# A change to a kernel

A Trainium2 kernel in raw Bass. Each change is traced through the code before it is run; then its result is given, and at the end why.

## The inputs

From the reference program:

~~~python
D_MODEL = 1024
BATCH = 1
SEQ = 512
DEPTH = 1
DEC_BATCH = 8
DEC_SEQ = 1
PAST_LEN = 2048
PAGE_SIZE = 128
F32 = jnp.float32
EPS = 1e-6
N_META = 16
N_BRANCH = 4
BRANCH_W = D_MODEL // N_BRANCH
HA = 4
DVA = BRANCH_W // HA
DQA = DVA // 2
QBLK = 128
HB = 4
DKB = BRANCH_W // HB
DVB = BRANCH_W // HB
RET_CHUNK = 128
ROPE_BASE = 10000.0
WC = BRANCH_W
HC = 4
BWC = WC // HC
CONV_W = 4
LRU_C = 8.0
HD = 4
DVD = BRANCH_W // HD
DKD = DVD // 2
GLA_RANK = 16
GLA_TAU = 16.0
GLA_CHUNK = 16
N_GROUPS = 4
EXP_PER_GROUP = 4
N_EXPERTS = N_GROUPS * EXP_PER_GROUP
TOP_K_IN = 2
D_EXPERT = 256
SPLITS = (HA * 2 * DQA, HA * 2 * DQA, HA * DVA,
          HB * DKB, HB * DKB, HB * DVB, HB * DVB,
          WC, WC,
          HD * DKD, HD * DKD, HD * DVD, HD * DVD, GLA_RANK)
IN_W = sum(SPLITS)
kernel_name = 'hybrid_diffattn_retention_rglru_gla_hmoe_step'
~~~

The reference program's inputs, by name, type and shape:

~~~text
x_prompt: float32 [1, 512, 1024]
x_sample: float32 [8, 1, 1024]
cache_k_a: float32 [1, 160, 128, 4, 64]
cache_v_a: float32 [1, 160, 128, 4, 64]
state_ret: float32 [1, 8, 4, 64, 64]
state_lru_h: float32 [1, 8, 256]
state_lru_conv: float32 [1, 8, 3, 256]
state_gla: float32 [1, 8, 4, 32, 64]
page_table: int32 [8, 16]
meta: float32 [16, 1024]
norm1: float32 [1, 1024]
w_in: float32 [1, 1024, 3088]
qn: float32 [1, 32]
kn: float32 [1, 32]
lam: float32 [1, 4, 32]
an: float32 [1, 64]
rn: float32 [1, 64]
conv_w: float32 [1, 4, 256]
conv_b: float32 [1, 256]
lru_wa: float32 [1, 4, 64, 64]
lru_ba: float32 [1, 256]
lru_wx: float32 [1, 4, 64, 64]
lru_bx: float32 [1, 256]
lru_lam: float32 [1, 256]
gla_w2: float32 [1, 16, 128]
gla_b: float32 [1, 128]
gn: float32 [1, 64]
w_branch: float32 [1, 4, 256, 1024]
w_merge: float32 [1, 1024, 4096]
b_merge: float32 [1, 4096]
w_out: float32 [1, 1024, 1024]
norm2: float32 [1, 1024]
rg_w: float32 [1, 1024, 4]
rg_b: float32 [1, 4]
re_w: float32 [1, 1024, 16]
re_b: float32 [1, 16]
ex_w1: float32 [1, 16, 1024, 256]
ex_w3: float32 [1, 16, 1024, 256]
ex_w2: float32 [1, 16, 256, 1024]
~~~

## The kernel

This version passes the check below. Parts that the changes do not touch are left out, as marked.

~~~python
from contextlib import ExitStack
import concourse.bass as bass
from concourse import mybir
F32 = mybir.dt.float32
I32 = mybir.dt.int32
ALU = mybir.AluOpType
ACT = mybir.ActivationFunctionType
X = mybir.AxisListType.X
P = 128
DM = 1024
KT = DM // P
META, SEQ, DEC = 16, 512, 8
L = META + SEQ
T = L + DEC
HT = T // 2
N = SEQ + DEC
HN = N // 2
NB = 5
TAIL = L - 4 * P
H = 4
PAST, PAGE = 2048, 128
PAGES = PAST // PAGE
HALF = PAGES // 2
SLOTS = PAGES + 1
XT = L + 2 * DEC
NV = 2
GROUPS = 64 // NV
NE = 16
PAIRS = NE // 2
OVER = 8
ROWS = (NE + OVER) * P
RB = N // NB
WCH = 1280
RING = 6
EPS = 1e-6
LAM0 = 0.8 - 0.6
NEG = -1.0e30
C_ID, C_PERM, C_B32, C_B64, C_ONE = 0, 128, 256, 384, 512
C_SEL = 640
C_COS = C_SEL + 159
C_SIN = C_COS + T
C_DT = C_SIN + T
C_MASK = C_DT + H * L
C_DEC = C_MASK + 144
C_GAM = C_DEC + NB * H
C_NEW = C_GAM + 2
C_EPS = C_NEW + 1
C_LT = C_EPS + 1
C_IO = C_LT + P
C_W = C_IO + 16
V_N1, V_N2, V_QN, V_KN, V_AN, V_RN, V_GN = 0, 8, 16, 17, 18, 19, 20
V_CW, V_CB, V_BA, V_BX, V_LL, V_GB, V_BM, V_RB = 22, 30, 32, 34, 36, 38, 39, 71
V_LAM, V_ST = 91, 219
V_WA = V_ST + 64
V_WX = V_WA + 256
V_RW = V_WX + 256
V_DA = V_RW + 160
V_G2 = V_DA + 128
V_W = V_G2 + 128
PROJ = (["AQ0", "AQ1", "AK0", "AK1", "V0", "V1", "V2", "V3", "AMS0", "AMS1", "AMS2", "AMS3",
# ... lines 61 to 67 left out
AT = {name: i for i, name in enumerate(PROJ)}
UNIT0 = AT["BK0"]
CHUNKS = ["AQ0", "AQ1", "AK0", "AK1", "V0", "V1", "V2", "V3", "BQ0", "BQ1", "BK0", "BK1",
          "BG0", "BG1", "CX0", "CX1", "CG0", "CG1", "DQ", "DK", "DV0", "DV1", "DR0", "DR1"]
N_IN = len(CHUNKS)
MERGES = [f"G{n}{m}" for n in "BC" for m in range(KT)] + [f"GD{m}" for m in range(KT)] + [f"GA{m}" for m in range(KT)]
BR = {"A": 0, "B": 2, "C": 4, "D": 6}
CH = CHUNKS + MERGES + ["DP0", "DP1"] + [f"WO{m}" for m in range(KT)]
CAT = {name: i for i, name in enumerate(CH)}
def program(nc, w_in, w_mg, w_dp, w_out, w_13, w_2, x_d, n2_d, xT_d, const_d, vec_d, ret0_d, gla0_d, kc, vc, pt, o):
    with ExitStack() as ctx:
        def sb(name, cols, dt=F32):
            return ctx.enter_context(nc.sbuf_tensor(name, [P, cols], dt))
        def sem(name):
            return ctx.enter_context(nc.semaphore(name))
        def scratch(name, shape):
            return nc.dram_tensor(name, shape, F32, kind="Internal").ap()
# ... lines 85 to 87 left out
        scr_x = scratch("scr_x", (ROWS, DM))
# ... lines 89 to 91 left out
        xn = sb("xn", KT * T)
        ring = sb("ring", RING * WCH)
        sgd = sb("sgd", KT * N)
        qk = sb("qk", 8 * T)
# ... lines 96 to 100 left out
        vtok = sb("vtok", NB * 512)
        br = sb("br", 8 * N)
        kv = sb("kv", SLOTS * 256)
        tmp = sb("tmp", 4288)
        qb = sb("qb", 2144)
# ... lines 106 to 108 left out
        pts = ctx.enter_context(nc.sbuf_tensor("pts", [1, DEC * PAGES], I32))
        itab = ctx.enter_context(nc.sbuf_tensor("itab", [P, 10 + OVER + 1], I32))
        ps = ctx.enter_context(nc.psum_tensor("ps", [P, 8, 512], F32))
        def cc(at, n=1, rows=slice(0, P)):
            return cst[rows, at:at + n]
        def vv(at, n=1, rows=slice(0, P)):
            return vec[rows, at:at + n]
        def view(t, off, *dims):
            n = 1
            for d in dims:
                n *= d
            a = t[:, off:off + n]
            if len(dims) == 1:
                return a
            names = "abcd"[:len(dims)]
            return a.rearrange(f"p ({' '.join(names)}) -> p {' '.join(names)}", **dict(zip(names[1:], dims[1:])))
# ... lines 125 to 157 left out
        S = view(cst, C_DT, DEC, SLOTS, 8)
        W = view(cst, C_DT + 1088, DEC, SLOTS, 4)
# ... lines 160 to 167 left out
        das = sgt[0:16, 0:T]
        hres = [view(tmp, b * DM, DM)[0:RB] for b in range(4)] + [bg[0:RB, 0:DM]]
        tk = [view(xn, b * DM, DM)[0:RB] for b in range(4)] + [cg[0:RB, 0:DM]]
        tT = view(qk, 0, KT, N)
        n2row = dqk[0:RB, 0:DM]
        lg = view(ea, 0, NB, 20)
        rt = view(ea, 100, 20, NB, 4)
        f1, f2, sel, pos = [view(dr, 80 * i, NB, 4, 4) for i in range(4)]
        tot = view(dr, 320, NB, NE)
        ecnt, eov, eend, edel = [view(dr, 400 + 16 * i, NE) for i in range(4)]
        ecmp = view(dr, 464, OVER, NE)
        pos_f, tab_f = view(dr, 600, 10), view(dr, 610, OVER + 1)
        w13b = [view(kv, 0, KT, 512), view(br, 0, KT, 512)]
        w2b = [view(sgd, 0, 2, DM), view(sgd, 2048, 2, DM)]
        xe = [view(ring, DM * i, DM) for i in range(2)]
        xeT = [view(ring, 2 * DM + DM * i, KT, P) for i in range(2)]
        yb = [view(ring, 4 * DM + DM * i, 2, 512) for i in range(2)]
        si = [view(ring, 6 * DM + 256 * i, 256) for i in range(2)]
        hm = [view(ring, 6 * DM + 512 + 256 * i, 256) for i in range(2)]
        hT = [view(cx, 256 * i, 2, P) for i in range(2)]
        y1 = [view(kv, b * DM, DM)[0:RB] for b in range(4)] + [view(xn, 0, DM)[0:RB]]
        y2 = [view(br, b * DM, DM)[0:RB] for b in range(4)] + [view(xn, DM, DM)[0:RB]]
        w_ld = [sem(f"w_ld{i}") for i in range(RING)]
        ld_x, ld_c, ld_v, ld_pt, ld_g0 = sem("ld_x"), sem("ld_c"), sem("ld_v"), sem("ld_pt"), sem("ld_g0")
        ld_rs, ld_q = sem("ld_rs"), sem("ld_q")
        x_sq = sem("x_sq")
        xms, xsd, xn_ok = sem("xms"), sem("xsd"), sem("xn_ok")
        pj, pj_free = sem("pj"), sem("pj_free")
# ... lines 196 to 208 left out
        s_mx, s_mxt, s_mx1, s_mxm, s_sub, s_exp, s_sum, s_tot, s_w = [sem(f"smp{i}") for i in range(9)]
        a_raw, a_osq = sem("a_raw"), sem("a_osq")
        la_z, la_e, la_m, s_dv = sem("la_z"), sem("la_e"), sem("la_m"), sem("s_dv")
        vb_ld = [sem("vb_ld0"), sem("vb_ld1")]
        vb_s0, g_scan, g_st, g_p, g_mm = sem("vb_s0"), sem("g_scan"), sem("g_st"), sem("g_p"), sem("g_mm")
        d_raw, d_sq = sem("d_raw"), sem("d_sq")
        wo, wo_free, ld_x2 = sem("wo"), sem("wo_free"), sem("ld_x2")
        wo_rd = [sem("wo_rd0"), sem("wo_rd1")]
        ld_n2, h_sq, n2_sd, t_ok = sem("ld_n2"), sem("h_sq"), sem("n2_sd"), sem("t_ok")
        tt_t, tt_a, tt_d, lgm = sem("tt_t"), sem("tt_a"), sem("tt_d"), sem("lgm")
        r1, r2, sel_ok, rank_ok, idx_ok = sem("r1"), sem("r2"), sem("sel_ok"), sem("rank_ok"), sem("idx_ok")
        zero_ok, zeroed, xs_ok = sem("zero_ok"), sem("zeroed"), sem("xs_ok")
        m_w13, m_w2 = [sem("m_w13_0"), sem("m_w13_1")], [sem("m_w2_0"), sem("m_w2_1")]
        m_xe, m_yst = [sem("m_xe0"), sem("m_xe1")], [sem("m_yst0"), sem("m_yst1")]
        m_t, m_tev, m_h1, m_si, m_h = sem("m_t"), sem("m_tev"), sem("m_h1"), sem("m_si"), sem("m_h")
        m_ht, m_htev, m_y, m_ya, m_yd = sem("m_ht"), sem("m_htev"), sem("m_y"), sem("m_ya"), sem("m_yd")
        o_go, o_ld, o_t, o_tev, o_h1 = sem("o_go"), sem("o_ld"), sem("o_t"), sem("o_tev"), sem("o_h1")
        o_si, o_h, o_ht, o_htev, o_y, o_ya, o_yd, o_st = [sem(f"o_{k}") for k in ("si", "h", "ht", "htev", "y", "ya", "yd", "st")]
        yg, y_ok = [sem(f"yg{b}") for b in range(NB)], sem("y_ok")
        dch, ach, pch, outs = sem("dch"), sem("ach"), sem("pch"), sem("outs")
        y_out = sem("y_out")
        kv0, ea_ok, rst_out, rs_out = sem("kv0"), sem("ea_ok"), sem("rst_out"), sem("rs_out")
        k_out, par, lam_e, c_st = sem("k_out"), sem("par"), sem("lam_e"), sem("c_st")
        block = ctx.enter_context(nc.Block())
        def on_rows(idx):
            return bass.IndirectOffsetOnAxis(ap=idx, axis=0)
        class Chain:
            def __init__(self, eng, s):
                self.eng, self.s, self.n = eng, s, 0
            def __call__(self, ins):
                self.n += 1
                ins.then_inc(self.s, 1)
                self.eng.wait_ge(self.s, self.n)
        def bank2(pair, w, base=0):
            return ps[:, 2 * pair + base:2 * pair + base + 2, 0:w]
        def fold(a, w):
            return a.rearrange("p (a b) -> p a b", a=2)
        POOL_OUTS = 4
        @block.sync
        def _(sp):
            def reader_done(c):
                name = CH[c]
                if name in MERGES and name[1] != "D":
                    sp.wait_ge(pj, AT["P" + name[1:]] + 1)
                elif name.startswith("DP"):
                    sp.wait_ge(pj, AT[f"PD{4 * int(name[2]) + 3}"] + 1)
                elif name.startswith("WO"):
                    sp.wait_ge(wo_rd[int(name[2])], 1)
                else:
                    sp.wait_ge(pj, AT[name] + 1)
            def chunk(c):
                name = CH[c]
# ... lines 261 to 270 left out
                s = c % RING
                sp.dma_start(ring[:, s * WCH:s * WCH + n], src).then_inc(w_ld[s], 16)
            def cache(j):
                b, half, is_v = j % 16 // 2, j % 2, j // 16
                if j >= 2:
                    i = j - 2
                    sp.wait_ge(*((k_used, i + 1) if i < 16 else (v_used, i - 15)))
                if j == 0:
                    sp.wait_ge(ld_pt, 16)
# ... lines 280 to 292 left out
            def values(j):
                if j >= 2:
                    sp.wait_ge(g_p, j - 1)
                    sp.wait_ge(g_st, j - 1)
                else:
                    sp.wait_ge(s_dv, 16)
                    sp.wait_ge(br_ok, 2)
                for h in range(H):
                    src = scr_dv[h * 64 + j * NV:h * 64 + (j + 1) * NV, :]
                    sp.dma_start(vb[32 * h:32 * h + 32, j % 2, :, :], src.partition_broadcast(32))\
                      .then_inc(vb_ld[j % 2], 16)
# ... lines 304 to 342 left out
            for j in range(2, GROUPS):
                while c < min(CAT["GA0"] + (j - 2) // 4 + 4, len(CH)):
                    chunk(c)
                    c += 1
                values(j)
            while c < len(CH):
                chunk(c)
                c += 1
            sp.wait_ge(g_mm, GROUPS)
            for b in range(NB):
                sp.dma_start(hres[b], x_d[b * RB:(b + 1) * RB, :]).then_inc(ld_x2, 16)
            sp.dma_start(n2row, n2_d.partition_broadcast(RB).rearrange("p a n -> p (a n)")).then_inc(ld_n2, 16)
            sp.wait_ge(br_ok, 4)
            sp.dma_start(w13b[0], w_13[0]).then_inc(m_w13[0], 16)
            sp.wait_ge(pj, len(PROJ))
            sp.dma_start(w13b[1], w_13[1]).then_inc(m_w13[1], 16)
            sp.wait_ge(mg_used, 4 * KT)
            for i in range(2):
                sp.dma_start(w2b[i], w_2[i]).then_inc(m_w2[i], 16)
            sp.wait_ge(xs_ok, 16 * 2 * NB)
            for i in range(2):
                sp.dma_start(xe[i], scr_x[i * P:(i + 1) * P, :]).then_inc(m_xe[i], 16)
            with sp.Fori(1, PAIRS) as q:
                for s in range(2):
                    i = q * 2 + s
                    sp.wait_ge(m_h1, i - 1)
                    sp.dma_start(w13b[s], w_13[bass.ds(i, 1), :, :, :].rearrange("a p k n -> (a p) k n")).then_inc(m_w13[s], 16)
                    sp.wait_ge(m_t, i - 1)
                    sp.dma_start(xe[s], scr_x[bass.ds(i * P, P), :]).then_inc(m_xe[s], 16)
                    sp.wait_ge(m_y, i - 1)
                    sp.dma_start(w2b[s], w_2[bass.ds(i, 1), :, :, :].rearrange("a p k n -> (a p) k n")).then_inc(m_w2[s], 16)
            sp.wait_ge(idx_ok, 1)
            n_over = sp.value_load(itab[0:1, 10 + OVER:11 + OVER], min_val=0, max_val=OVER)
            with sp.If(n_over > 0):
                sp.wait_ge(m_h1, NE)
                sp.wait_ge(m_y, NE)
                sp.wait_ge(m_t, NE)
                with sp.Fori(0, n_over) as i:
                    sp.wait_ge(o_go, i + 1)
                    e = sp.value_load(itab[0:1, bass.ds(i + 10, 1)], min_val=0, max_val=NE - 1)
                    sp.dma_start(w13b[0], w_13[bass.ds(e, 1), :, :, :].rearrange("a p k n -> (a p) k n")).then_inc(o_ld, 16)
                    sp.dma_start(w2b[0], w_2[bass.ds(e, 1), :, :, :].rearrange("a p k n -> (a p) k n")).then_inc(o_ld, 16)
                    sp.dma_start(xe[0], scr_x[bass.ds(i * P + NE * P, P), :]).then_inc(o_ld, 16)
            for b in range(NB):
                sp.wait_ge(y_ok, b + 1)
# ... lines 388 to 390 left out
        def _(pe):
            def loaded(c):
                pe.wait_ge(w_ld[c % RING], 16 * (c // RING + 1))
            def wsl(c, k, n=P):
                s = c % RING * WCH
                return ring[:, s + k * P:s + k * P + n]
            def free(t):
                if t >= 2:
                    pe.wait_ge(pj_free, t - 1)
            def stat(name, lhsT, srcs, hw):
                t = AT[name]
                free(t)
                for h in range(2):
                    for i, s in enumerate(srcs):
                        mm = pe.matmul(ps[:, 2 * (t % 2) + h, 0:hw], lhsT, s[:, h * hw:(h + 1) * hw],
                                       start=(i == 0), stop=(i == len(srcs) - 1))
                mm.then_inc(pj, 1)
            def tiled(name, hw=HT, col0=0):
                t, c = AT[name], CAT[name]
                free(t)
                loaded(c)
                for h in range(2):
                    for k in range(KT):
                        mm = pe.matmul(ps[:, 2 * (t % 2) + h, 0:hw], wsl(c, k),
                                       xnv[:, k, col0 + h * hw:col0 + (h + 1) * hw], start=(k == 0), stop=(k == KT - 1))
                mm.then_inc(pj, 1)
            pe.wait_ge(ld_c, 16)
            for k in range(KT):
# ... lines 419 to 425 left out
            def values_tile(i):
                t, c = AT[f"V{i}"], CAT[f"V{i}"]
                free(t)
                loaded(c)
                for b in range(NB):
                    rows = min(P, T - b * P)
                    for k in range(KT):
                        mm = pe.matmul(ps[0:rows, 2 * (t % 2) + b // 4, (b % 4) * P:(b % 4 + 1) * P],
                                       xnv[:, k, b * P:b * P + rows], wsl(c, k), start=(k == 0), stop=(k == KT - 1))
                mm.then_inc(pj, 1)
            def scores(s):
                h, i = s // 4, s % 4
# ... lines 438 to 451 left out
            def wt_at(b):
                return (6, P * b) if b < 4 else (7, 0)
            def transposes(s):
                i = s % 4
                pe.wait_ge(scomb, s + 1)
                if s >= 1:
                    pe.wait_ge(swt_ev, s)
                if i == 3:
                    pe.wait_ge(sav_ev, s)
                for b in range(i + 2):
                    rows = P if b <= i else META
                    bk, c0 = wt_at(b)
                    mm = pe.transpose(ps[0:rows, bk, c0:c0 + P], prb[:, s % 2, 0, b * P:b * P + rows], ident)
                mm.then_inc(swt, 1)
            def weighted(s):
                h, i = s // 4, s % 4
                pe.wait_ge(swt_ev, s + 1)
                if s >= 1:
                    pe.wait_ge(sav_ev, s)
                if i == 2:
                    pe.wait_ge(sexp, 2 * s + 4)
                for b in range(i + 2):
                    rows = P if b <= i else META
                    mm = pe.matmul(ps[64 * (h % 2):64 * (h % 2) + 64, 7, 384:512], vt[0:rows, b, h * 64:h * 64 + 64],
                                   wtb[0:rows, s % 2, b, :], start=(b == 0), stop=(b == i + 1))
                mm.then_inc(sav, 1)
            def extras(name):
                s = AT[name] - UNIT0
                if s == 0:
                    pe.wait_ge(a_ok, 4)
                if 2 <= s < 18:
                    weighted(s - 2)
                if 1 <= s < 17:
                    transposes(s - 1)
                if 0 <= s < 16:
                    scores(s)
            for name in PROJ[:AT["LA"] + 1]:
# ... lines 489 to 496 left out
                elif name.startswith("AMS"):
                    pe.wait_ge(a_sq, int(name[3]) + 1)
                    stat(name, cc(C_B32, P), [asq[:, int(name[3]), :]], HT)
                elif name.startswith("ROT"):
                    pe.wait_ge(pj_free, AT["BK1"] + 1)
                    stat(name, cc(C_PERM, P), [bqk[:, int(name[3]), :]], HT)
                elif name == "DA":
                    free(t)
                    for h in range(2):
                        for k in range(KT):
                            mm = pe.matmul(ps[0:16, 2 * (t % 2) + h, 0:HT], vv(V_DA + 16 * k, 16),
                                           xnv[:, k, h * HT:(h + 1) * HT], start=(k == 0), stop=(k == KT - 1))
                    mm.then_inc(pj, 1)
                elif name == "LA":
                    free(t)
                    pe.wait_ge(pj_free, AT["DA"] + 1)
                    for h in range(2):
                        mm = pe.matmul(ps[:, 2 * (t % 2) + h, 0:HT], vv(V_G2, P, slice(0, 16)),
                                       das[:, h * HT:(h + 1) * HT], start=True, stop=True)
                    mm.then_inc(pj, 1)
                else:
                    tiled(name)
# ... lines 519 to 527 left out
            def ret_scores(u):
                h, j = units[u]
                rows, t0 = min(P, L - j * P), max(META, j * P)
                r = slice(64 * (h % 2), 64 * (h % 2) + 64)
                if u >= 2:
                    pe.wait_ge(at_w, u - 1)
                pe.matmul(ps[0:rows, 4 + u % 2, 0:L - t0], bqk[r, 2 + h // 2, j * P:j * P + rows],
                          bqk[r, h // 2, t0:L], start=True, stop=True).then_inc(at_s, 1)
            def ret_out(u):
                h, j = units[u]
                rows, t0 = min(P, L - j * P), max(META, j * P)
                pe.wait_ge(at_w, u + 1)
                pe.matmul(ps[64 * (h % 2):64 * (h % 2) + 64, 6 + h // 2, t0 - META:SEQ],
                          vt[0:rows, j, 256 + h * 64:256 + h * 64 + 64], atb[0:rows, u % 2, 0:L - t0],
                          start=(j == 0), stop=(j == NB - 1)).then_inc(at_o, 1)
# ... lines 543 to 579 left out
            def gate_tile(n, m):
                tiled(f"G{n}{m}", HN, META)
            def branch_tile(n, m):
# ... lines 583 to 588 left out
                for h in range(2):
                    for k in range(2):
                        w = (wsl(CAT["DP0"] + m // 4, (m % 4) * 2 + k) if n == "D" else wsl(CAT[f"G{n}{m}"], KT + k))
                        mm = pe.matmul(ps[:, 2 * (t % 2) + h, 0:HN], w,
                                       brv[:, BR[n] + k, h * HN:(h + 1) * HN], start=(k == 0), stop=(k == 1))
                mm.then_inc(pj, 1)
            for i, n in enumerate("BC"):
                for m in range(KT):
# ... lines 597 to 602 left out
            pe.wait_ge(s_mx1, 1)
            pe.matmul(ps[:, 5, 0:64], mxb, cst[0:64, C_ID:C_ID + 64], start=True, stop=True).then_inc(s_mxm, 1)
            gate_tile("D", 0)
            pe.wait_ge(s_sum, 1)
            pe.matmul(ps[:, 5, 64:128], cc(C_ONE, P), sm, start=True, stop=True).then_inc(s_tot, 1)
            gate_tile("D", 1)
            pe.wait_ge(s_w, 1)
            def sample_values(j):
                b, half = j // 2, j % 2
                ns = HALF + half
                pe.wait_ge(kv_ld[half], (128, 144)[half] * (DEC + b + 1))
                for s in range(ns):
                    for t in range(2):
                        mm = pe.matmul(ps[:, 4 + t, 256 + 2 * b:256 + 2 * b + 2], kvb[half][:, s, t * P:(t + 1) * P],
                                       W[:, b, half * HALF + s, 2 * t:2 * t + 2],
                                       start=(half == 0 and s == 0), stop=(half == 1 and s == ns - 1))
                mm.then_inc(v_used, 1)
# ... lines 620 to 630 left out
            def gla(j):
                pe.wait_ge(g_p, j + 1)
                for i in range(NV):
                    v = j * NV + i
                    g, v32 = v // 32, v % 32
                    lhsT = cst[:, C_SEL + 31 - v32:C_SEL + 31 - v32 + P]
                    pe.matmul(ps[:, 6 + g, 0:SEQ], lhsT, pbv[:, j % 2, i, 0:SEQ], start=(v32 == 0), stop=(v32 == 31))
                    mm = pe.matmul(ps[:, 4, g * DEC:(g + 1) * DEC], lhsT, pbv[:, j % 2, i, SEQ + 1:L:2],
                                   start=(v32 == 0), stop=(v32 == 31))
                mm.then_inc(g_mm, 1)
# ... lines 641 to 654 left out
            pe.wait_ge(mg_used, 4 * KT)
            pe.wait_ge(pj_free, len(PROJ))
            for c8 in range(8):
                half, kp = c8 // 4, c8 % 4
# ... lines 659 to 682 left out
            for b in range(NB):
                pe.wait_ge(tt_a, b + 1)
                pe.wait_ge(tt_d, b + 1)
                for k in range(KT):
                    mm = pe.matmul(ps[0:RB, 6, b * 32:b * 32 + 20], tT[:, k, b * RB:(b + 1) * RB],
                                   vv(V_RW + 20 * k, 20), start=(k == 0), stop=(k == KT - 1))
            mm.then_inc(lgm, 1)
            pe.wait_ge(sel_ok, 1)
            selm = sel[0:RB].rearrange("p b g e -> p (b g e)")
            pe.matmul(ps[0:RB, 4, 0:NB * NE], cst[0:RB, C_LT:C_LT + RB], selm, start=True, stop=True)
            pe.matmul(ps[:, 5, 0:NB * NE], cst[0:RB, C_ONE:C_ONE + P], selm, start=True, stop=True).then_inc(rank_ok, 1)
            def rows_T(s):
                for k in range(KT):
                    mm = pe.transpose(ps[:, k // 4, (k % 4) * P:(k % 4 + 1) * P], xe[s][:, k * P:(k + 1) * P], ident)
                return mm
            def hidden(s):
                for k in range(KT):
                    mm = pe.matmul(ps[:, 2 + s, :], xeT[s][:, k, :], w13b[s][:, k, :], start=(k == 0), stop=(k == KT - 1))
                return mm
            def hidden_T(s):
                for f in range(2):
                    mm = pe.transpose(ps[:, 4 + s, f * P:(f + 1) * P], hm[s][:, f * P:(f + 1) * P], ident)
                return mm
            def outputs(s):
                for n in range(2):
                    for f in range(2):
                        mm = pe.matmul(ps[:, 6 + n, :], hT[s][:, f, :], w2b[s][:, f, n * 512:(n + 1) * 512],
                                       start=(f == 0), stop=(f == 1))
                return mm
            def step(q, s, last=False):
                i, o_ = q * 2 + s, 1 - s
                def end_h():
                    pe.wait_ge(m_h, i)
                    hidden_T(o_).then_inc(m_ht, 1)
                def end_y():
                    pe.wait_ge(m_htev, i)
                    pe.wait_ge(m_w2[o_], q * 16 + 16 * s)
                    if not (isinstance(i, int) and i < 2):
                        pe.wait_ge(m_ya, i - 1)
                        pe.wait_ge(m_yd, i - 1)
                    outputs(o_).then_inc(m_y, 1)
                first = isinstance(i, int) and i == 0
                if not first:
                    end_h()
                pe.wait_ge(m_tev, i + 1)
                pe.wait_ge(m_w13[s], q * 16 + 16)
                hidden(s).then_inc(m_h1, 1)
                if not last:
                    pe.wait_ge(m_xe[o_], q * 16 + 16 * s + 16)
                    rows_T(o_).then_inc(m_t, 1)
                if not first:
                    end_y()
            pe.wait_ge(m_xe[0], 16)
            rows_T(0).then_inc(m_t, 1)
            step(0, 0)
            step(0, 1)
            with pe.Fori(1, PAIRS - 1) as q:
                step(q, 0)
                step(q, 1)
            step(PAIRS - 1, 0)
            step(PAIRS - 1, 1, last=True)
            pe.wait_ge(m_h, NE)
            hidden_T(1).then_inc(m_ht, 1)
            pe.wait_ge(m_htev, NE)
            pe.wait_ge(m_w2[1], 16 * PAIRS)
            pe.wait_ge(m_ya, NE - 1)
            pe.wait_ge(m_yd, NE - 1)
            outputs(1).then_inc(m_y, 1)
            pe.wait_ge(idx_ok, 1)
            n_over = pe.value_load(itab[0:1, 10 + OVER:11 + OVER], min_val=0, max_val=OVER)
            with pe.If(n_over > 0):
                pe.wait_ge(m_ya, NE)
                pe.wait_ge(m_yd, NE)
                with pe.Fori(0, n_over) as i:
                    pe.wait_ge(o_ld, i * 48 + 48)
                    rows_T(0).then_inc(o_t, 1)
                    pe.wait_ge(o_tev, i + 1)
                    hidden(0).then_inc(o_h1, 1)
                    pe.wait_ge(o_h, i + 1)
                    hidden_T(0).then_inc(o_ht, 1)
                    pe.wait_ge(o_htev, i + 1)
                    outputs(0).then_inc(o_y, 1)
        @block.scalar
        def _(act):
            link = Chain(act, ach)
            act.dma_start(cst[:, :], const_d).then_inc(ld_c, 16)
            act.dma_start(vec[:, :], vec_d).then_inc(ld_v, 16)
            act.wait_ge(ld_x, 16)
            for k in range(KT):
                if k >= 2:
                    act.wait_ge(xms, k - 1)
                act.activation(view(kv, (k % 2) * T, T), xraw[:, k, :], ACT.Square).then_inc(x_sq, 1)
            act.wait_ge(ld_c, 16)
            act.wait_ge(ld_v, 16)
            eps = cc(C_EPS)
            act.wait_ge(xms, KT)
            act.activation(fold(view(kv, 0, T), HT), bank2(2, HT), ACT.Sqrt, bias=eps, scale=1.0 / DM).then_inc(xsd, 1)
            act.activation(xxs[:, :, :, 0:3], view(vec, V_ST, 2, DEC, 3), ACT.Copy).then_inc(c_st, 1)
            act.wait_ge(par, 1)
# ... lines 782 to 784 left out
            def ready(name):
                act.wait_ge(pj, AT[name] + 1)
                return 2 * (AT[name] % 2)
            def pair(name, w):
                b = ready(name)
                return ps[:, b:b + 2, 0:w]
            def copy(name, dst, w, func=ACT.Copy, **kw):
                act.activation(fold(dst, w), pair(name, w), func, **kw).then_inc(pj_free, 1)
            def spread(name, dst, off=0, scale=1.0, smp=None):
                b = ready(name)
                act.activation(dst[:, off:off + HT], ps[:, b, 0:HT], ACT.Copy, scale=scale)
                act.activation(dst[:, off + HT:off + L], ps[:, b + 1, 0:L - HT], ACT.Copy, scale=scale)
                act.activation(smp, ps[:, b + 1, L - HT:HT], ACT.Copy, scale=scale).then_inc(pj_free, 1)
            def exps(s):
# ... lines 799 to 802 left out
                for m in range(2):
                    act.wait_ge(smx, 2 * s + (2 if i == 3 else m + 1))
                    nb = sc[:, 8 + 2 * (s % 2) + m:9 + 2 * (s % 2) + m]
                    ins = act.activation(prb[:, s % 2, m, 0:min(n, 512)], ps[:, 4 + m, 0:min(n, 512)], ACT.Exp, bias=nb,
# ... lines 807 to 812 left out
            def wt_copy(s):
                i = s % 4
                act.wait_ge(swt, s + 1)
                if s >= 2:
                    act.wait_ge(sav, s - 1)
                act.activation(wtb[:, s % 2, 0:i + 1, :], ps[:, 6, 0:(i + 1) * P].rearrange("p (a b) -> p a b", b=P),
                               ACT.Copy)
                src = ps[0:META, 7, 0:P] if i == 3 else ps[0:META, 6, P * (i + 1):P * (i + 2)]
                act.activation(wtb[0:META, s % 2, i + 1, :], src, ACT.Copy).then_inc(swt_ev, 1)
            for name in PROJ[:AT["LA"] + 1]:
                t = AT[name]
# ... lines 824 to 916 left out
            def merge(n, m, i):
                if i >= 2:
                    act.wait_ge(mg_used, i - 1)
                if i == 0:
                    act.wait_ge(br_ok, 1)
                copy(f"G{n}{m}", sgtv[:, i % 2, :], HN, ACT.Sigmoid, bias=vv(V_BM + 8 * "ABCD".index(n) + m))
                copy(f"P{n}{m}", ptv[:, i % 2, :], HN)
                act.wait_ge(pj_free, AT[f"P{n}{m}"] + 1)
                act.sem_inc(mg, 1)
# ... lines 926 to 962 left out
            for b in range(NB):
                act.wait_ge(wo_free, NB + b + 1)
                if b:
                    act.wait_ge(h_sq, b)
                act.activation(sgt[0:RB, 0:DM], hres[b], ACT.Square, accum_out=sc[0:RB, 40 + b:41 + b]).then_inc(h_sq, 1)
            act.wait_ge(h_sq, NB)
            act.activation(sc[0:RB, 45:50], sc[0:RB, 40:45], ACT.Sqrt, bias=cst[0:RB, C_EPS:C_EPS + 1], scale=1.0 / DM)\
# ... lines 970 to 978 left out
            def rows_copy(s):
                return act.activation(xeT[s].rearrange("p (a k) n -> p a (k n)", a=2), ps[:, 0:2, :], ACT.Copy)
            def silu(s):
                return act.activation(si[s], ps[:, 2 + s, 0:256], ACT.Silu)
            def out_copy(s):
                return act.activation(yb[s][:, 0, :], ps[:, 6, :], ACT.Copy)
            def step(q, s, last=False):
                i, o_ = q * 2 + s, 1 - s
                act.wait_ge(m_h1, i + 1)
                silu(s).then_inc(m_si, 1)
                if not last:
                    act.wait_ge(m_t, i + 2)
                    rows_copy(o_).then_inc(m_tev, 1)
                if isinstance(i, int) and i == 0:
                    return
                act.wait_ge(m_y, i)
                if not (isinstance(i, int) and i < 3):
                    act.wait_ge(m_yst[o_], q * 16 - (16 if s == 0 else 0))
                out_copy(o_).then_inc(m_ya, 1)
            act.wait_ge(m_t, 1)
            rows_copy(0).then_inc(m_tev, 1)
            step(0, 0)
# ... lines 1001 to 1007 left out
            step(PAIRS - 1, 1, last=True)
            act.wait_ge(m_y, NE)
            act.wait_ge(m_yst[1], 16 * (PAIRS - 1))
            out_copy(1).then_inc(m_ya, 1)
            act.wait_ge(idx_ok, 1)
            n_over = act.value_load(itab[0:1, 10 + OVER:11 + OVER], min_val=0, max_val=OVER)
            with act.If(n_over > 0):
                act.wait_ge(m_yst[0], 16 * PAIRS)
                with act.Fori(0, n_over) as i:
                    act.wait_ge(o_t, i + 1)
                    rows_copy(0).then_inc(o_tev, 1)
                    act.wait_ge(o_h1, i + 1)
                    silu(0).then_inc(o_si, 1)
                    act.wait_ge(o_y, i + 1)
                    out_copy(0).then_inc(o_ya, 1)
        @block.vector
        def _(dve):
# ... lines 1025 to 1058 left out
            def causal_max(s):
                i = s % 4
                n = META + P * (i + 1)
                for m in range(2):
# ... lines 1063 to 1067 left out
                    if i < 3:
                        dve.tensor_reduce(nb, main[:, 0:k], X, ALU.max, negate=True).then_inc(smx, 1)
                    else:
                        dve.wait_ge(sco, 2 * s + 2)
# ... lines 1072 to 1088 left out
            def av_copy(s):
                h, i = s // 4, s % 4
                dve.wait_ge(sav, s + 1)
                if s == 0:
                    dve.wait_ge(zeroed, 16 * (NE + 2 * OVER))
                r = slice(64 * (h % 2), 64 * (h % 2) + 64)
                dve.tensor_copy(brv[r, h // 2, P * i:P * (i + 1)], ps[r, 7, 384:512]).then_inc(sav_ev, 1)
            def rotate(i):
                dve.wait_ge(pj_free, AT[f"ROT{i}"] + 1)
                link(tt(rot[:, i % 2, :], rot[:, i % 2, :], cc(C_SIN, T), ALU.mult))
                link(tt(bqk[:, i, :], bqk[:, i, :], cc(C_COS, T), ALU.mult))
                tt(bqk[:, i, :], bqk[:, i, :], rot[:, i % 2, :], ALU.add).then_inc(rot_ok, 1)
# ... lines 1101 to 1207 left out
            def gla(j):
                v = vb[:, j % 2, :, :]
                dve.wait_ge(vb_s0, j + 1)
                link(tt(v, v, kx, ALU.mult))
                vf = v.rearrange("p a t -> p (a t)")
                link(dve.tensor_tensor_scan(vf, ea[:, :], vf, 0.0, ALU.mult, ALU.add))
                dve.sem_inc(g_scan, 1)
                if j >= 2:
                    dve.wait_ge(g_mm, j - 1)
                tt(pbv[:, j % 2, :, :], v[:, :, META:XT], qx, ALU.mult).then_inc(g_p, 1)
            def a_norm():
                for t in range(2):
                    dve.wait_ge(pj_free, AT[f"AOS{t}"] + 1)
                    link(dve.reciprocal(osd[:, t, :], osd[:, t, :]))
                    ins = stt(brv[:, t, :], brv[:, t, :], sc[:, 22:23], osd[:, t, :], ALU.mult, ALU.mult)
                ins.then_inc(br_ok, 1)
# ... lines 1224 to 1244 left out
            for b in range(NB):
                dve.wait_ge(tt_t, b + 1)
                dve.tensor_copy(tT[:, 4:8, b * RB:(b + 1) * RB],
                                ps[:, 2 * (b % 2) + 1, :].rearrange("p (k n) -> p k n", n=P)[:, :, 0:RB]).then_inc(tt_d, 1)
            dve.wait_ge(lgm, 1)
            R = slice(0, RB)
            l_ = lg[R, :, :]
# ... lines 1252 to 1255 left out
            def first_of(oh, eq, c):
                link(dve.tensor_copy(oh[:, :, 0:1], eq[:, :, 0:1]))
                link(dve.tensor_copy(c, eq[:, :, 0:1]))
                for i in range(1, 4):
                    link(tt(oh[:, :, i:i + 1], eq[:, :, i:i + 1], c, ALU.is_gt))
                    link(tt(c, c, eq[:, :, i:i + 1], ALU.max))
# ... lines 1262 to 1324 left out
            def h_mult(s):
                return tt(hm[s], si[s], ps[:, 2 + s, 256:512], ALU.mult)
            def hT_copy(s):
                return dve.tensor_copy(hT[s].rearrange("p f n -> p (f n)"), ps[:, 4 + s, 0:256])
            def out_copy(s):
                return dve.tensor_copy(yb[s][:, 1, :], ps[:, 7, :])
            def step(q, s):
                i, o_ = q * 2 + s, 1 - s
                if not (isinstance(i, int) and i == 0):
                    dve.wait_ge(m_ht, i)
                    hT_copy(o_).then_inc(m_htev, 1)
                dve.wait_ge(m_si, i + 1)
                h_mult(s).then_inc(m_h, 1)
                if isinstance(i, int) and i == 0:
                    return
                dve.wait_ge(m_y, i)
                if not (isinstance(i, int) and i < 3):
                    dve.wait_ge(m_yst[o_], q * 16 - (16 if s == 0 else 0))
                out_copy(o_).then_inc(m_yd, 1)
            step(0, 0)
            step(0, 1)
# ... lines 1346 to 1350 left out
            dve.wait_ge(m_ht, NE)
            hT_copy(1).then_inc(m_htev, 1)
            dve.wait_ge(m_y, NE)
            dve.wait_ge(m_yst[1], 16 * (PAIRS - 1))
            out_copy(1).then_inc(m_yd, 1)
            n_over = dve.value_load(itab[0:1, 10 + OVER:11 + OVER], min_val=0, max_val=OVER)
            with dve.If(n_over > 0):
                dve.wait_ge(m_yst[0], 16 * PAIRS)
                with dve.Fori(0, n_over) as i:
                    dve.wait_ge(o_si, i + 1)
                    h_mult(0).then_inc(o_h, 1)
                    dve.wait_ge(o_ht, i + 1)
                    hT_copy(0).then_inc(o_htev, 1)
                    dve.wait_ge(o_y, i + 1)
                    out_copy(0).then_inc(o_yd, 1)
            for b in range(NB):
# ... lines 1367 to 1370 left out
        def _(pool):
# ... lines 1372 to 1382 left out
            for i in range(NE + OVER):
                pool.dma_start(scr_x[i * P:(i + 1) * P, :], zero).then_inc(zeroed, 16)
            for i in range(NE, NE + OVER):
                pool.dma_start(scr_y[i * P:(i + 1) * P, :], zero).then_inc(zeroed, 16)
# ... lines 1387 to 1401 left out
            def merge(i, n, m):
                pool.wait_ge(mg, i + 1)
                p_ = ptv[:, i % 2, :]
                g = sgv[:, m, :] if n == "D" else sgtv[:, i % 2, :]
                if i < KT:
                    pool.tensor_tensor(acc[:, m, :], g, p_, ALU.mult).then_inc(mg_used, 1)
                else:
                    link(pool.tensor_tensor(p_, g, p_, ALU.mult))
                    pool.tensor_tensor(acc[:, m, :], acc[:, m, :], p_, ALU.add).then_inc(mg_used, 1)
# ... lines 1411 to 1415 left out
            def fill(j):
                pool.wait_ge(vb_ld[j % 2], 64 * (j // 2 + 1))
                pool.tensor_copy(vb[:, j % 2, :, L:XT:2], view(g0, 0, 64, DEC)[:, j * NV:(j + 1) * NV, :]).then_inc(vb_s0, 1)
            def states(j):
                pool.wait_ge(g_scan, j + 1)
                pool.tensor_copy(gst[:, :, j * NV:(j + 1) * NV].rearrange("p n v -> p v n"), vb[:, j % 2, :, L - 1:XT:2])\
                    .then_inc(g_st, 1)
# ... lines 1423 to 1443 left out
            def store(q, s):
                i = q * 2 + s
                pool.wait_ge(m_ya, i + 1)
                pool.wait_ge(m_yd, i + 1)
                dst = scr_y[i * P:(i + 1) * P, :] if isinstance(i, int) else scr_y[bass.ds(i * P, P), :]
                pool.dma_start(dst, yb[s].rearrange("p a n -> p (a n)")).then_inc(m_yst[s], 16)
# ... lines 1450 to 1503 left out
_OUT = {"y": (N, DM), "k": (P, 2, T), "v": (T, 256), "ret_p": (64, H, 64), "ret_s": (P, 2, DEC, 64),
        "c": (P, 2, 36), "gla": (P, 1 + DEC, 64)}
def kernel(**inputs):
# ... lines 1507 to 1510 left out
    def cols(v):
        return np.ascontiguousarray(v.reshape(-1, P).T)
    def tiles(w):
        return w.reshape(KT, P, -1).transpose(1, 0, 2)
# ... lines 1515 to 1528 left out
    w_13 = np.concatenate([a["ex_w1"][0].reshape(NE, KT, P, 256), a["ex_w3"][0].reshape(NE, KT, P, 256)], 3).transpose(0, 2, 1, 3)
    w_2 = a["ex_w2"][0].reshape(NE, 2, P, DM).transpose(0, 2, 1, 3)
# ... lines 1531 to 1534 left out
    v[:, V_QN], v[:, V_KN] = np.tile(a["qn"][0], 4), np.tile(a["kn"][0], 4)
    v[:, V_AN], v[:, V_RN] = np.tile(a["an"][0], 2), np.tile(a["rn"][0], 2)
    v[:, V_GN], v[:, V_GN + 1] = np.tile(a["gn"][0][:32], 4), np.tile(a["gn"][0][32:], 4)
# ... lines 1538 to 1561 left out
    for name, arr in (("w_in", w_in), ("w_mg", w_mg), ("w_dp", w_dp), ("w_out", w_out), ("w_13", w_13), ("w_2", w_2),
# ... lines 1563 to 1567 left out
        args.append(nc.dram_tensor("in_" + name, arr.shape, mybir.dt.from_np(arr.dtype), kind="ExternalInput").ap())
    o = {k: nc.dram_tensor("out_" + k, s, F32, kind="ExternalOutput").ap() for k, s in _OUT.items()}
# ... lines 1570 to 1586 left out
~~~

## The check

Each version is built for the chip and then run in the instruction-level simulator with its race detector on. The run must end, and the outputs must be finite and agree with the reference within bounds. A version can fail by a data race, a semaphore race, a deadlock, NaN or inf, wrong values, a read of memory that it has not written, or a refusal by the build. The simulator fills memory that was never written with NaN and refuses most reads of bytes that still belong to an earlier tile. The race detector takes semaphore waits and drains, with what follows from them, as order. Queue order serves between TensorE's matmuls and transposes, except in the row-tile case below; on another engine it does not order a compute instruction's write after an earlier compute instruction's read, whatever the distance. It also counts as data races, when nothing orders them, two engines on one PSUM bank and 32-partition quadrant, reads included; two matmuls from different row tiles of one tiling mode into one bank and quadrant; and two Pool instructions in which different Q7 cores both read or both write the same 16 partitions, the cores being counted from each operand's start partition. A wait on an engine's compute instruction covers its earlier compute instructions. Most reads of SBUF or PSUM bytes last written under another tensor's name are refused, padding included.

## Change 1, to the kernel above

~~~diff
--- before.py
+++ after.py
@@ -27,6 +27,7 @@
 GROUPS = 64 // NV
 NE = 16
 PAIRS = NE // 2
+DEEP = 4
 OVER = 8
 ROWS = (NE + OVER) * P
 RB = N // NB
@@ -177,8 +178,8 @@
         ecnt, eov, eend, edel = [view(dr, 400 + 16 * i, NE) for i in range(4)]
         ecmp = view(dr, 464, OVER, NE)
         pos_f, tab_f = view(dr, 600, 10), view(dr, 610, OVER + 1)
-        w13b = [view(kv, 0, KT, 512), view(br, 0, KT, 512)]
-        w2b = [view(sgd, 0, 2, DM), view(sgd, 2048, 2, DM)]
+        w13b = [view(t, 0, KT, 512) for t in (kv, br, qk, xn)]
+        w2b = [view(sgd, 0, 2, DM), view(sgd, 2 * DM, 2, DM), view(qb, 0, 2, DM), view(vtok, 0, 2, DM)]
         xe = [view(ring, DM * i, DM) for i in range(2)]
         xeT = [view(ring, 2 * DM + DM * i, KT, P) for i in range(2)]
         yb = [view(ring, 4 * DM + DM * i, 2, 512) for i in range(2)]
@@ -218,7 +219,7 @@
         tt_t, tt_a, tt_d, lgm = sem("tt_t"), sem("tt_a"), sem("tt_d"), sem("lgm")
         r1, r2, sel_ok, rank_ok, idx_ok = sem("r1"), sem("r2"), sem("sel_ok"), sem("rank_ok"), sem("idx_ok")
         zero_ok, zeroed, xs_ok = sem("zero_ok"), sem("zeroed"), sem("xs_ok")
-        m_w13, m_w2 = [sem("m_w13_0"), sem("m_w13_1")], [sem("m_w2_0"), sem("m_w2_1")]
+        m_w = [sem(f"m_w{i}") for i in range(DEEP)]
         m_xe, m_yst = [sem("m_xe0"), sem("m_xe1")], [sem("m_yst0"), sem("m_yst1")]
         m_t, m_tev, m_h1, m_si, m_h = sem("m_t"), sem("m_tev"), sem("m_h1"), sem("m_si"), sem("m_h")
         m_ht, m_htev, m_y, m_ya, m_yd = sem("m_ht"), sem("m_htev"), sem("m_y"), sem("m_ya"), sem("m_yd")
@@ -352,25 +353,32 @@
             for b in range(NB):
                 sp.dma_start(hres[b], x_d[b * RB:(b + 1) * RB, :]).then_inc(ld_x2, 16)
             sp.dma_start(n2row, n2_d.partition_broadcast(RB).rearrange("p a n -> p (a n)")).then_inc(ld_n2, 16)
+            def expert(i, w):
+                w1, w2 = (w_13[i], w_2[i]) if isinstance(i, int) else \
+                    [m[bass.ds(i, 1), :, :, :].rearrange("a p k n -> (a p) k n") for m in (w_13, w_2)]
+                sp.dma_start(w13b[w], w1).then_inc(m_w[w], 16)
+                sp.dma_start(w2b[w], w2).then_inc(m_w[w], 16)
+            def rows(i, s):
+                src = scr_x[i * P:(i + 1) * P, :] if isinstance(i, int) else scr_x[bass.ds(i * P, P), :]
+                sp.dma_start(xe[s], src).then_inc(m_xe[s], 16)
             sp.wait_ge(br_ok, 4)
-            sp.dma_start(w13b[0], w_13[0]).then_inc(m_w13[0], 16)
-            sp.wait_ge(pj, len(PROJ))
-            sp.dma_start(w13b[1], w_13[1]).then_inc(m_w13[1], 16)
             sp.wait_ge(mg_used, 4 * KT)
-            for i in range(2):
-                sp.dma_start(w2b[i], w_2[i]).then_inc(m_w2[i], 16)
+            expert(0, 0)
+            expert(1, 1)
+            sp.wait_ge(lgm, 1)
+            expert(2, 2)
             sp.wait_ge(xs_ok, 16 * 2 * NB)
-            for i in range(2):
-                sp.dma_start(xe[i], scr_x[i * P:(i + 1) * P, :]).then_inc(m_xe[i], 16)
-            with sp.Fori(1, PAIRS) as q:
-                for s in range(2):
-                    i = q * 2 + s
-                    sp.wait_ge(m_h1, i - 1)
-                    sp.dma_start(w13b[s], w_13[bass.ds(i, 1), :, :, :].rearrange("a p k n -> (a p) k n")).then_inc(m_w13[s], 16)
-                    sp.wait_ge(m_t, i - 1)
-                    sp.dma_start(xe[s], scr_x[bass.ds(i * P, P), :]).then_inc(m_xe[s], 16)
-                    sp.wait_ge(m_y, i - 1)
-                    sp.dma_start(w2b[s], w_2[bass.ds(i, 1), :, :, :].rearrange("a p k n -> (a p) k n")).then_inc(m_w2[s], 16)
+            rows(0, 0)
+            rows(1, 1)
+            expert(3, 3)
+            with sp.Fori(1, NE // DEEP) as q:
+                for w in range(DEEP):
+                    sp.wait_ge(m_y, q * DEEP + (w - DEEP + 1))
+                    expert(q * DEEP + w, w)
+                    rows(q * DEEP + (w - 2), w % 2)
+            for i in (NE - 2, NE - 1):
+                sp.wait_ge(m_t, i - 1)
+                rows(i, i % 2)
             sp.wait_ge(idx_ok, 1)
             n_over = sp.value_load(itab[0:1, 10 + OVER:11 + OVER], min_val=0, max_val=OVER)
             with sp.If(n_over > 0):
@@ -695,59 +703,52 @@
                 for k in range(KT):
                     mm = pe.transpose(ps[:, k // 4, (k % 4) * P:(k % 4 + 1) * P], xe[s][:, k * P:(k + 1) * P], ident)
                 return mm
-            def hidden(s):
+            def hidden(s, w):
                 for k in range(KT):
-                    mm = pe.matmul(ps[:, 2 + s, :], xeT[s][:, k, :], w13b[s][:, k, :], start=(k == 0), stop=(k == KT - 1))
+                    mm = pe.matmul(ps[:, 2 + s, :], xeT[s][:, k, :], w13b[w][:, k, :], start=(k == 0), stop=(k == KT - 1))
                 return mm
             def hidden_T(s):
                 for f in range(2):
                     mm = pe.transpose(ps[:, 4 + s, f * P:(f + 1) * P], hm[s][:, f * P:(f + 1) * P], ident)
                 return mm
-            def outputs(s):
+            def outputs(s, w):
                 for n in range(2):
                     for f in range(2):
-                        mm = pe.matmul(ps[:, 6 + n, :], hT[s][:, f, :], w2b[s][:, f, n * 512:(n + 1) * 512],
+                        mm = pe.matmul(ps[:, 6 + n, :], hT[s][:, f, :], w2b[w][:, f, n * 512:(n + 1) * 512],
                                        start=(f == 0), stop=(f == 1))
                 return mm
-            def step(q, s, last=False):
-                i, o_ = q * 2 + s, 1 - s
-                def end_h():
+            def step(q, w):
+                i, s, o_ = q * DEEP + w, w % 2, 1 - w % 2
+                first, last = (isinstance(i, int) and i == n for n in (0, NE - 1))
+                if not first:
                     pe.wait_ge(m_h, i)
                     hidden_T(o_).then_inc(m_ht, 1)
-                def end_y():
-                    pe.wait_ge(m_htev, i)
-                    pe.wait_ge(m_w2[o_], q * 16 + 16 * s)
-                    if not (isinstance(i, int) and i < 2):
-                        pe.wait_ge(m_ya, i - 1)
-                        pe.wait_ge(m_yd, i - 1)
-                    outputs(o_).then_inc(m_y, 1)
-                first = isinstance(i, int) and i == 0
-                if not first:
-                    end_h()
                 pe.wait_ge(m_tev, i + 1)
-                pe.wait_ge(m_w13[s], q * 16 + 16)
-                hidden(s).then_inc(m_h1, 1)
+                pe.wait_ge(m_w[w], q * 32 + 32)
+                hidden(s, w).then_inc(m_h1, 1)
                 if not last:
-                    pe.wait_ge(m_xe[o_], q * 16 + 16 * s + 16)
+                    pe.wait_ge(m_xe[o_], q * (8 * DEEP) + 16 * ((w + 1) // 2 + 1))
                     rows_T(o_).then_inc(m_t, 1)
                 if not first:
-                    end_y()
+                    end(i, w)
+            def end(i, w):
+                pe.wait_ge(m_htev, i)
+                if not (isinstance(i, int) and i < 2):
+                    pe.wait_ge(m_ya, i - 1)
+                    pe.wait_ge(m_yd, i - 1)
+                outputs((w - 1) % 2, (w - 1) % DEEP).then_inc(m_y, 1)
             pe.wait_ge(m_xe[0], 16)
             rows_T(0).then_inc(m_t, 1)
-            step(0, 0)
-            step(0, 1)
-            with pe.Fori(1, PAIRS - 1) as q:
-                step(q, 0)
-                step(q, 1)
-            step(PAIRS - 1, 0)
-            step(PAIRS - 1, 1, last=True)
+            for w in range(DEEP):
+                step(0, w)
+            with pe.Fori(1, NE // DEEP - 1) as q:
+                for w in range(DEEP):
+                    step(q, w)
+            for w in range(DEEP):
+                step(NE // DEEP - 1, w)
             pe.wait_ge(m_h, NE)
             hidden_T(1).then_inc(m_ht, 1)
-            pe.wait_ge(m_htev, NE)
-            pe.wait_ge(m_w2[1], 16 * PAIRS)
-            pe.wait_ge(m_ya, NE - 1)
-            pe.wait_ge(m_yd, NE - 1)
-            outputs(1).then_inc(m_y, 1)
+            end(NE, 0)
             pe.wait_ge(idx_ok, 1)
             n_over = pe.value_load(itab[0:1, 10 + OVER:11 + OVER], min_val=0, max_val=OVER)
             with pe.If(n_over > 0):
@@ -757,11 +758,11 @@
                     pe.wait_ge(o_ld, i * 48 + 48)
                     rows_T(0).then_inc(o_t, 1)
                     pe.wait_ge(o_tev, i + 1)
-                    hidden(0).then_inc(o_h1, 1)
+                    hidden(0, 0).then_inc(o_h1, 1)
                     pe.wait_ge(o_h, i + 1)
                     hidden_T(0).then_inc(o_ht, 1)
                     pe.wait_ge(o_htev, i + 1)
-                    outputs(0).then_inc(o_y, 1)
+                    outputs(0, 0).then_inc(o_y, 1)
         @block.scalar
         def _(act):
             link = Chain(act, ach)
~~~

### Trace

1. The diff, in order.
 - `DEEP = 4` is new.
 - `w13b` gets four slots (kv, br, qk, xn) and `w2b` four (two in sgd, then qb, vtok).
 - `m_w13` and `m_w2` (four semaphores) become `m_w[0..3]`.
 - SP: `expert` and `rows` helpers, new prologue waits, a loop over groups of four experts, and a tail for rows 14 and 15.
 - PE: `hidden(s, w)` and `outputs(s, w)`, a new `step(q, w)` and `end(i, w)`, and loops by four. PSUM banks are unchanged (0-1, 2+s, 4+s, 6-7).
 - The overflow path passes slot 0.

2. Do the views fit? A `w13b` view has 8*512 = 4096 columns. kv has 17*256 = 4352, br has 8*520 = 4160, and qk and xn have 8*536 = 4288 each. A `w2b` view has 2048 columns: sgd holds 4096 of its 4160, qb has 2144 and vtok has 2560. All fit. No tensor grows and the semaphore count stays at four. The operands are float32 SBUF, as before, so they are legal for TensorE and DMA.

3. Are the earlier contents of slots 0 and 1 finished with? `expert(0, 0)` follows `br_ok` 4 and `mg_used` 4*KT = 32. Slot 1 in br formerly followed `pj >= len(PROJ)`, and that wait is gone. Merge 31 on Pool waits for `mg`, which ACT increments after `pj_free` for the branch tile, and that follows the PE tile's completion. So `mg_used` 32 covers every branch matmul that reads br. WO tiles may come later in PROJ, but the names show them using acc and not br. This closes as far as the printed lines go.

4. Slot 2 overwrites qk, where tT lives. The printed readers of tT are the router matmuls, and the last of them carries `.then_inc(lgm, 1)`. SP waits `lgm` 1 before `expert(2, 2)`. TensorE matmuls complete in program order, as the Trainium skill states in "TensorE: Matmul & The Clock Gate", so one increment covers them all. Closed for tT.

5. Slot 3 overwrites xn, which holds `tk[0..3]`, the source of the scatter into scr_x. SP waits `xs_ok` 16*2*NB = 160 before `expert(3, 3)`, so all ten scatters have landed. `y1[4]` and `y2[4]` also sit in xn, and their gathers lie in combine, which is partly left out. They need rows stored after the last expert, but the gating line is unseen.

6. qb and vtok are newly overwritten. Could an output DMA still be reading vtok? The store of "v" and its completion wait are not printed, nor are all the views over qb. This stays open and carries no finding.

7. `m_w` counts: two DMAs of 16 per expert. Expert 4q+w brings `m_w[w]` to 32(q+1), and PE waits `q * 32 + 32`. That is the full total, so a mixture of partial increments cannot meet it. The next pair on that slot is issued only after a later `m_y`. The waits at q = 0, 1 and 3 are 32, 64 and 128, against loads 1, 2 and 4 of the slot. These agree.

8. Is slot reuse safe? For expert i = 4q+w, SP waits `m_y >= 4q + w - 3 = i - 3`. `m_y` reaches n when the outputs of expert n-1 are done, so i-3 covers expert i-4, the previous holder of slot w. At i = 4 the value is 1, at i = 9 it is 6, and at i = 15 it is 12. The overwrite is safe.

9. Row loads: the prologue issues `rows(0, 0)` and `rows(1, 1)`. Loop trip i issues rows i-2, giving rows 2 to 13, and the tail gives rows 14 and 15 after `m_t` 13 and 14. Every row tile is loaded once. Row r = i-2 overwrites xe of row i-4, whose transposes precede its outputs, so there is no overwrite hazard.

10. PE's `m_xe` wait is `q * 32 + 16 * ((w + 1) // 2 + 1)`.
 - Step 0 (w = 0, o_ = 1): `m_xe[1] >= 16`, row 1.
 - Step 1 (w = 1, o_ = 0): `m_xe[0] >= 32`, the second load of xe[0], which is row 2.
 - Step 2: `m_xe[1] >= 32`, row 3.
 - Step 3: `m_xe[0] >= 48`, row 4.
 The numbers match the rows wanted.

11. Can row 2 arrive when step 1 asks for it? SP's first loop trip, q = 1 and w = 0, runs these in order: `sp.wait_ge(m_y, q * DEEP + (w - DEEP + 1))`, which is `m_y >= 1`; then `expert(4, 0)`; then `rows(2, 0)`. The question becomes who raises `m_y` to 1. Its only increments are in `end`, through `outputs(...).then_inc(m_y, 1)`.

12. PE in order from the start:
 - `m_xe[0]` 16, `rows_T(0)`.
 - Step 0: `m_tev` 1, `m_w[0]` 32, `hidden(0, 0)`, `m_xe[1]` 16, `rows_T(1)`. It is `first`, so there is no `end`.
 - Step 1: `m_h` 1, `hidden_T(0)`, `m_tev` 2, `m_w[1]` 32, `hidden(1, 1)`, then `pe.wait_ge(m_xe[0], 32)`, then `rows_T(0)`, and only then `end(1, 1)`, the first increment of `m_y`.
 PE therefore needs row 2 before it raises `m_y` to 1, while SP needs `m_y` at 1 before it issues row 2. Neither can proceed.

13. Does anything else feed either semaphore? `m_xe[0]` is raised only by SP's `rows(·, 0)`, and the prologue gives it 16. Overflow traffic uses `o_ld` and comes later. The old SP loop waited `m_h1 >= 1` and `m_t >= 1` before loading xe for i = 2, and took the `m_y` wait only before `w2b`. In the same PE order, `m_t` 1 is met before step 1, so the old version had no cycle.

14. The rest, briefly. `end(NE, 0)` gives `outputs(1, 3)`, matching expert 15, and waits for `m_ya` and `m_yd` 15. Its missing `m_w` wait is covered because hidden waits for both loads of the slot. The overflow path waits for `m_h1`, `m_y` and `m_t` to reach 16 before it reuses slot 0. Neither part is reached.

15. Weighing: the cycle between `m_y >= 1` on SP and `m_xe[0] >= 32` on PE is certain on every schedule and needs no unseen line. A race on vtok or qb is possible but rests on unprinted lines. The forecast is that the run stops at expert step 1, with SP and PE waiting on each other and ACT, DVE and Pool starved behind them.

Verdict before the run: it deadlocks (chance of passing: 2 in 100).

### Result

The version deadlocked.

~~~text
DeadlockException: Deadlock detected!
simulate(): machine quiescent with 53 timeline(s) still parked — deadlock:
  core 0 I-10058: parked on SemWait { wait: SyncWait { sync_type: semaphore, id: 219, ant_name: Some("m_y"), wait_mode: sem_ge_reg, wait_value: None, wait_reg: Some("SP_tmp_4046") }, receive_overhead_ns: 0 }
  core 0 I-6704: parked on SemWait { wait: SyncWait { sync_type: semaphore, id: 208, ant_name: Some("m_xe0"), wait_mode: sem_ge_imm, wait_value: Some(32), wait_reg: None }, receive_overhead_ns: 29 }
  core 0 I-7712: parked on SemWait { wait: SyncWait { sync_type: semaphore, id: 212, ant_name: Some("m_t"), wait_mode: sem_ge_imm, wait_val
~~~

## Trying a fix

Step 12 found this cycle. The message's `m_y` wait with a register value is SP's first loop trip, value 1; `m_xe0` with value 32 is PE's wait for row 2 in step 1. The third entry, on `m_t`, is cut before its value.

~~~diff
--- before.py
+++ after.py
@@ -374,7 +374,8 @@
             with sp.Fori(1, NE // DEEP) as q:
                 for w in range(DEEP):
+                    sp.wait_ge(m_t, q * DEEP + (w - DEEP + 1))
+                    rows(q * DEEP + (w - 2), w % 2)
                     sp.wait_ge(m_y, q * DEEP + (w - DEEP + 1))
                     expert(q * DEEP + w, w)
-                    rows(q * DEEP + (w - 2), w % 2)
             for i in (NE - 2, NE - 1):
                 sp.wait_ge(m_t, i - 1)
~~~

Row i-2 now waits only for `m_t` i-3, the transposes of row i-4, its predecessor in `xe`. Row 2 needs `m_t` 1, met before step 1, and row k+1 needs at most `m_y` k-1, which step k-1 supplies. Expert i keeps its `m_y` i-3 guard. Counts and space are unchanged. The remaining risk is an earlier use of vtok or qb in left-out lines, such as an output DMA still reading vtok. Chance of passing: 77 in 100.

The patched version passed the check.

The run confirms that loading the row tile behind `m_t` and ahead of `m_y` cures the cycle, with all four weight slots kept; it was not run on a chip. The forecast's "waits only for `m_t` i-3" is too strong: from row 3 on, SP also reaches the load after the previous trip's `m_y` wait, so rows 3 to 13 keep that order. The passing check found no fault in vtok or qb.

## Why change 1 failed

A wait cannot be met if its only remaining increment lies behind it in the cycle; this follows from the printed code. Before the change, xe was loaded after its own `m_t` wait and ahead of the `m_y` wait of the same trip.

A chip would hang as well (not run): the Trainium skill's page "Debugging Trainium Hangs" names an unsatisfiable set of semaphore waits as a cause.

The trace in hindsight. Steps 11 and 12 decided it, with the 32 from step 10 and step 13's search for other sources of either semaphore. Step 3 rested partly on a guess, that the WO tiles use acc because "the names show" it; those lines are left out. Steps 5 and 6 rested on left-out lines and said so. The patched version keeps the same slots in `xn`, `qb` and `vtok`, so the simulator reports no race or wrong value there; the possible race of step 15 is not a fault in that check, and this says nothing about the chip. Step 9's overwrite order holds, but it left progress to step 11.

To carry over. When a load is moved behind a wait for a later stage of its consumer, check whether the consumer needs that load before it can signal that stage; run the first loop trip on both engines with real semaphore values.
